# A change to a kernel

A Trainium2 kernel in Tile. Each change is traced through the code before it is run; then its result is given, and at the end why.

## The inputs

From the reference program:

~~~python
D_MODEL = 1024
BATCH = 1
SEQ = 1024
DEPTH = 1
D_FF = 2816
CONV_K = 4
CHUNK = 64
EPS = 1e-6
GDN_HEADS = 8
GDN_HEAD_DIM = 128
GDN_W = GDN_HEADS * GDN_HEAD_DIM
SSM_HEADS = 16
SSM_HEAD_DIM = 64
SSM_GROUPS = 2
SSM_STATE = 128
SSM_W = SSM_HEADS * SSM_HEAD_DIM
SSM_BC_W = 2 * SSM_GROUPS * SSM_STATE
MIX_W = GDN_W + SSM_W
IN_W = 4 * GDN_W + 2 * GDN_HEADS + 2 * SSM_W + SSM_BC_W + SSM_HEADS
DT_MIN = 0.001
DT_MAX = 0.1
A_MIN = 1.0
A_MAX = 16.0
kernel_name = "hybrid_gdn_mamba2_macaron"
_drawn_inputs = setup_inputs
def setup_inputs(seed: int = 0) -> dict:
    key = jax.random.key(seed)
    ks = jax.random.split(key, 23)
    f32 = jnp.float32
    def dense(k, shape, fan_in):
        return jax.random.normal(k, shape, f32) * (fan_in ** -0.5)
    def gain(k, shape):
        return 1.0 + 0.02 * jax.random.normal(k, shape, f32)
    def dt_bias(k, n):
        dt = jnp.exp(jax.random.uniform(k, (DEPTH, n), f32, math.log(DT_MIN), math.log(DT_MAX)))
        return dt + jnp.log(-jnp.expm1(-dt))
    def a_log(k, n):
        return jnp.log(jax.random.uniform(k, (DEPTH, n), f32, A_MIN, A_MAX))
    return {
        "x": jax.random.normal(ks[0], (BATCH, SEQ, D_MODEL), f32),
        "ffn1_norm": gain(ks[1], (DEPTH, D_MODEL)),
        "ffn1_w_gate": dense(ks[2], (DEPTH, D_MODEL, D_FF), D_MODEL),
        "ffn1_w_up": dense(ks[3], (DEPTH, D_MODEL, D_FF), D_MODEL),
        "ffn1_w_down": dense(ks[4], (DEPTH, D_FF, D_MODEL), D_FF),
        "mix_norm": gain(ks[5], (DEPTH, D_MODEL)),
        "w_in": dense(ks[6], (DEPTH, D_MODEL, IN_W), D_MODEL),
        "gdn_conv_w": dense(ks[7], (DEPTH, CONV_K, 3 * GDN_W), CONV_K),
        "gdn_a_log": a_log(ks[8], GDN_HEADS),
        "gdn_dt_bias": dt_bias(ks[9], GDN_HEADS),
        "gdn_norm_w": gain(ks[10], (DEPTH, GDN_HEAD_DIM)),
        "ssm_conv_w": dense(ks[11], (DEPTH, CONV_K, SSM_W + SSM_BC_W), CONV_K),
        "ssm_conv_b": 0.02 * jax.random.normal(ks[12], (DEPTH, SSM_W + SSM_BC_W), f32),
        "ssm_a_log": a_log(ks[13], SSM_HEADS),
        "ssm_dt_bias": dt_bias(ks[14], SSM_HEADS),
        "ssm_d": 1.0 + 0.1 * jax.random.normal(ks[15], (DEPTH, SSM_HEADS), f32),
        "ssm_norm_w": gain(ks[16], (DEPTH, SSM_W)),
        "w_out": dense(ks[17], (DEPTH, MIX_W, D_MODEL), MIX_W),
        "ffn2_norm": gain(ks[18], (DEPTH, D_MODEL)),
        "ffn2_w_gate": dense(ks[19], (DEPTH, D_MODEL, D_FF), D_MODEL),
        "ffn2_w_up": dense(ks[20], (DEPTH, D_MODEL, D_FF), D_MODEL),
        "ffn2_w_down": dense(ks[21], (DEPTH, D_FF, D_MODEL), D_FF),
        "final_norm": gain(ks[22], (D_MODEL,)),
    }
def setup_inputs(seed=0):
    import zlib
    import numpy as np
    out = dict(_drawn_inputs(seed))
    spreads = {}
    factors = {'ffn1_norm': 5.068,
     'mix_norm': 2.769,
     'gdn_norm_w': 53.665,
     'ssm_conv_b': 19.326,
     'ssm_norm_w': 119.6,
     'ffn2_norm': 28.744,
     'final_norm': 22.579,
     'ssm_d': 39.44}
    for name, (base, spread) in spreads.items():
        noise = np.random.default_rng([zlib.crc32(name.encode()), seed]).standard_normal(out[name].shape)
        drawn = base * np.exp(spread * noise) if base else spread * noise
        out[name] = jnp.asarray(drawn.astype(out[name].dtype))
    for name, factor in factors.items():
        out[name] = (out[name] * factor).astype(out[name].dtype)
    return out
~~~

## The kernel

This version passes the check below. Parts that the changes do not touch are left out, as marked.

~~~python
from contextlib import ExitStack, nullcontext
import numpy as np
import concourse.bacc as bacc
import concourse.bass as bass
import concourse.tile as tile
from concourse import bass_utils, mybir
from concourse._compat import with_exitstack
from concourse.masks import make_identity
F32 = mybir.dt.float32
F32R = mybir.dt.float32r
I32 = mybir.dt.int32
BF16 = mybir.dt.bfloat16
AF = mybir.ActivationFunctionType
ALU = mybir.AluOpType
AX = mybir.AxisListType
PSUM = bass.MemoryType.PSUM
DRAM = bass.MemoryType.DRAM
P = 128
L = 1024
D = 1024
NB = L // P
NK = D // P
D_FF = 2816
NF2 = D_FF // 256
EPS = 1e-6
GH = 8
SH = 16
NG = GH + SH
DOWN_STEPS = [(i, min(2, NF2 - i)) for i in range(0, NF2, 2)]
COL_Q, COL_K, COL_V, COL_GZ = 0, 1024, 2048, 3072
COL_BA = 4096
COL_SZ = 4112
COL_XS = 5136
COL_B = 6160
COL_C = 6416
COL_DT = 6672
NEG = -1.0e30
@with_exitstack
def kernel_body(
    ctx: ExitStack, tc: tile.TileContext,
    x, ffn1_norm, ffn1_w_gate, ffn1_w_up, ffn1_w_down, mix_norm, w_in,
    gdn_conv_w, gdn_a_log, gdn_dt_bias, gdn_norm_w,
    ssm_conv_w, ssm_conv_b, ssm_a_log, ssm_dt_bias, ssm_d, ssm_norm_w, w_out,
    ffn2_norm, ffn2_w_gate, ffn2_w_up, ffn2_w_down, final_norm, out,
):
    nc = tc.nc
    V, A, G, T = nc.vector, nc.scalar, nc.gpsimd, nc.tensor
    ps = ctx.enter_context(tc.tile_pool(name="ps", bufs=1, space=PSUM))
    dram = ctx.enter_context(tc.tile_pool(name="dram", bufs=1, space=DRAM))
    const = ctx.enter_context(tc.tile_pool(name="const", bufs=1))
    wp = ctx.enter_context(tc.tile_pool(name="wp", bufs=2))
    ha = ctx.enter_context(tc.tile_pool(name="ha", bufs=1, reuse_waits="tile"))
    PS_BUFS = {"pj": 3, "mx": 2, "sc": 2, "oo": 1}
    def psum(tag):
        return ps.tile([P, 512], F32, name="ps_" + tag, tag=tag, bufs=PS_BUFS[tag])
    x_v = x[0].rearrange("(b p) d -> p b d", p=P)
    out_v = out[0].rearrange("(b p) d -> p b d", p=P)
    x_scr = dram.tile([P, NB, D], F32, name="x_scr")
    z_scr = [dram.tile([P, L], F32, name=f"z_scr{i}") for i in range(GH)]
# ... lines 60 to 66 stand in the diff
    ident = const.tile([P, P], F32, name="ident")
    make_identity(nc, ident)
    triu = const.tile([P, P], F32, name="triu")
    G.memset(triu, 1.0)
    G.affine_select(out=triu, in_=triu, compare_op=ALU.is_ge, fill=0.0, base=0,
                    pattern=[[1, P]], channel_multiplier=-1)
    ones = const.tile([P, P], F32, name="ones")
    G.memset(ones, 1.0)
    cols = const.tile([P, 96 + 48 + 12 + 9 + 24], F32, name="cols")
    cw_g = cols[:, 0:96].rearrange("p (t c) -> p t c", t=4)
    cw_s = cols[:, 96:144].rearrange("p (t c) -> p t c", t=4)
    cb_s = cols[:, 144:156]
    nw = cols[:, 156:165]
    nrm = [cols[:, 165 + 8 * i:173 + 8 * i] for i in range(3)]
    def load_cols(pool):
        st = pool.tile([96, P], F32, name="colst", tag="q")
        st2 = pool.tile([93, P], F32, name="colst2", tag="q")
        G.dma_start(out=st, in_=gdn_conv_w[0].rearrange("t (c p) -> (t c) p", p=P))
        G.dma_start(out=st2[0:48], in_=ssm_conv_w[0].rearrange("t (c p) -> (t c) p", p=P))
        G.dma_start(out=st2[48:60], in_=ssm_conv_b[0].rearrange("(c p) -> c p", p=P))
        G.dma_start(out=st2[60:61], in_=gdn_norm_w)
        G.dma_start(out=st2[61:69], in_=ssm_norm_w[0].rearrange("(c p) -> c p", p=P))
        for i, w in enumerate((ffn1_norm, mix_norm, ffn2_norm)):
            G.dma_start(out=st2[69 + 8 * i:77 + 8 * i], in_=w[0].rearrange("(c p) -> c p", p=P))
        pc = psum("mx")
        T.transpose(pc[:, 0:96], st, ident[0:96, 0:96])
        last = T.transpose(pc[:, 96:189], st2, ident[0:93, 0:93])
        return last, V.tensor_copy(cols, pc[:, 0:189])
    def rsqrt_into(pool, y, v, tag):
        n = v.shape[1]
        V.tensor_scalar(out=y.bitcast(I32), in0=v.bitcast(I32), scalar1=-0.5,
                        scalar2=1597463007.0, op0=ALU.mult, op1=ALU.add)
        t = pool.tile([P, n], F32, name="rs_t", tag=tag)
        for _ in range(3):
            V.scalar_tensor_tensor(out=t, in0=y, scalar=-0.5, in1=v, op0=ALU.mult, op1=ALU.mult)
            V.tensor_tensor(out=t, in0=t, in1=y, op=ALU.mult)
            V.scalar_tensor_tensor(out=y, in0=t, scalar=1.5, in1=y, op0=ALU.add, op1=ALU.mult)
    def mm3(o, wh, wl, mh, ml, first, last):
        T.matmul(o, lhsT=wh, rhs=mh, start=first, stop=False)
        T.matmul(o, lhsT=wh, rhs=ml, start=False, stop=False)
        T.matmul(o, lhsT=wl, rhs=mh, start=False, stop=last)
    def wsplit(pool, st, tag):
        sh = list(st.shape)
        hi = pool.tile(sh, F32R, name="whi" + tag, tag="whi" + tag)
        lo = pool.tile(sh, F32R, name="wlo" + tag, tag="wlo" + tag)
        for j in range(2):
            if sh[1] < NK:
                n = sh[1] // 2
                sl = (slice(None), slice(j * n, (j + 1) * n))
# ... lines 116 to 120 left out
    def load_cols_w(w, c0, c1=None):
        st = wp.tile([P, NK, 256], F32, name="wst", tag="wst")
        wv = w.rearrange("(k p) c -> p k c", p=P)
        if c1 is None:
            nc.sync.dma_start(out=st, in_=wv[:, :, c0:c0 + 256])
        else:
            nc.sync.dma_start(out=st[:, :, 0:P], in_=wv[:, :, c0:c0 + P])
# ... lines 128 to 145 left out
    def normalise(half, pool, xt, tags=None, jtag=None):
# ... lines 147 to 150 left out
        for i in range(4):
# ... lines 152 to 162 left out
            xns.append(xn)
        return xns
    def normalise_pairs(pool, xt, jtag):
        junk = ha.tile([P, 2, D], BF16, name="junk2", tag=jtag)
        sums = [pool.tile([P, 2], F32, name="ss") for _ in range(2)]
# ... lines 168 to 245 left out
    A_GROUPS = ((3, 2, 1, 5), (4, 7, 6))
    def a_load(w, p):
        raw = wp.tile([P, NK, 256], F32, name="wst", tag="wst")
        nc.sync.dma_start(out=raw, in_=w.rearrange("(k p) c -> p k c", p=P)[:, :, p * 256:(p + 1) * 256])
        return raw
    def a_ops(pool, *prods):
        hi = wp.tile([P, 4, 4, P], F32R, name="ah", tag="whi")
        lo = wp.tile([P, 4, 4, P], F32R, name="al", tag="wlo")
        for i, (raw, m, ops) in enumerate(prods):
            a11, a12 = raw[:, 0:4, 0:P], raw[:, 4:8, 0:P]
            a21, a22 = raw[:, 0:4, P:2 * P], raw[:, 4:8, P:2 * P]
# ... lines 257 to 288 left out
    def gate_up_all(pool, H, w_gate, w_up, scr, raws, ops, last, work, tail, side):
# ... lines 290 to 293 left out
        def next_load():
            raws.pop(0)
            if loads:
                pn, wn = loads.pop(0)
                raws.append(a_load(wn, pn))
# ... lines 299 to 302 left out
                for st in ops:
                    prod(H, st["c12"], st, 5, False)
        s12, s21 = (wtile(True, name) for name in ("sg12", "sg21"))
        nxt = [{}]
        def gated(o, bank, j):
            if j == 0:
                return A.activation(out=o, in_=bank, func=AF.Silu)
            return V.tensor_tensor(out=o, in0=bank, in1=o, op=ALU.mult)
        with tc.issue_after(last[0].ins), tc.issue_after(last[1].ins):
            for j, st in enumerate(ops):
                q, pp = st["m3"], st["m2"]
                V.tensor_tensor(out=q, in0=q, in1=pp, op=ALU.subtract)
                V.tensor_tensor(out=pp, in0=st["c21"], in1=q, op=ALU.add)
                V.tensor_tensor(out=pp, in0=pp, in1=st["c12"], op=ALU.subtract)
                if j == 0:
                    gated(s12, st["c12"], 0)
                    silu = gated(s21, st["c21"], 0)
                    grp = a_ops(pool, *((raws[0], m, nxt[0]) for m in A_GROUPS[0]))
        with tc.issue_after(silu.ins), tc.issue_after(grp[0].ins), tc.issue_after(grp[1].ins):
            grp = a_ops(pool, *((raws[0], m, nxt[0]) for m in A_GROUPS[1]))
        next_load()
        with tc.issue_after(grp[1].ins):
            gated(s12, ops[1]["c12"], 1)
            gated(s21, ops[1]["c21"], 1)
            for st in ops:
                V.tensor_tensor(out=st["m2"], in0=st["m7"], in1=st["m2"], op=ALU.add)
                V.tensor_tensor(out=st["m6"], in0=st["m6"], in1=st["m3"], op=ALU.add)
        for st in ops:
            open_bank(H, st, "c1", 1, None, "sc")
        def first_hid(after):
            with tc.issue_after(after[1].ins):
                for j, st in enumerate(ops):
                    pp, r = st["m2"], st["m6"]
                    V.tensor_tensor(out=pp, in0=st["c1"], in1=pp, op=ALU.add)
                    V.tensor_tensor(out=r, in0=st["c1"], in1=r, op=ALU.add)
                    if j == 0:
                        A.activation(out=pp, in_=pp, func=AF.Silu)
                        A.activation(out=r, in_=r, func=AF.Silu)
                        s11, s22 = pp, r
                V.tensor_tensor(out=s11, in0=pp, in1=s11, op=ALU.mult)
                V.tensor_tensor(out=s22, in0=r, in1=s22, op=ALU.mult)
                hid_store(work, scr, 0, s12, s22, s11, s21)
        sg = None
        for i, (p, w) in enumerate(todo):
            if i < 2:
                continue
            gate = w is w_gate
            st = nxt.pop(0)
# ... lines 351 to 357 stand in the diff
                    if i == 2 and grp == 0:
                        first_hid(made)
                elif tail:
                    tail.pop(0)()
                if raws and grp == 1:
                    next_load()
            def wt(name):
                return wtile(gate, name)
            open_bank(H, st, "c12", 3, pool.tile([P, 512], F32, name="m3", tag="q"))
            open_bank(H, st, "c21", 2, wt("m2"))
            open_bank(H, st, "c11", 1, wt("m1"))
            q, pp, r = st["m3"], st["m2"], st["m1"]
            V.tensor_tensor(out=q, in0=q, in1=pp, op=ALU.subtract)
            V.tensor_tensor(out=r, in0=r, in1=q, op=ALU.add)
            prod(H, st["c12"], st, 5, False)
            prep(0)
            prod(H, st["c21"], st, 4, False)
            V.tensor_tensor(out=pp, in0=st["c21"], in1=q, op=ALU.add)
            V.tensor_tensor(out=pp, in0=pp, in1=st["c12"], op=ALU.subtract)
            if gate:
                s12, s21 = wt("sg12"), wt("sg21")
                A.activation(out=s12, in_=st["c12"], func=AF.Silu)
                A.activation(out=s21, in_=st["c21"], func=AF.Silu)
            else:
                s11, s12, s21, s22 = sg
                V.tensor_tensor(out=s12, in0=st["c12"], in1=s12, op=ALU.mult)
                V.tensor_tensor(out=s21, in0=st["c21"], in1=s21, op=ALU.mult)
            prod(H, st["c11"], st, 7, False)
            V.tensor_tensor(out=pp, in0=st["c11"], in1=pp, op=ALU.add)
            open_bank(H, st, "c22", 6, None)
            prep(1)
            V.tensor_tensor(out=r, in0=st["c22"], in1=r, op=ALU.add)
            if gate:
                A.activation(out=pp, in_=pp, func=AF.Silu)
                A.activation(out=r, in_=r, func=AF.Silu)
                sg = pp, s12, s21, r
            else:
                V.tensor_tensor(out=s11, in0=pp, in1=s11, op=ALU.mult)
                V.tensor_tensor(out=s22, in0=r, in1=s22, op=ALU.mult)
                hid_store(work, scr, p, s12, s22, s11, s21)
    HID_OPS = {1: (0, 3, ALU.add), 2: (2, 3, ALU.add), 3: (0,), 4: (3,), 5: (0, 1, ALU.add),
               6: (2, 0, ALU.subtract), 7: (1, 3, ALU.subtract)}
    W_OPS = {1: (0, 3, ALU.add), 2: (0,), 3: (1, 3, ALU.subtract), 4: (2, 0, ALU.subtract), 5: (3,),
             6: (0, 1, ALU.add), 7: (2, 3, ALU.add)}
    DOWN_ORDER = (3, 2, 5, 4, 1, 6, 7)
    BANKS_A, BANKS_B = ("pj", "pj", "pj", "oo"), ("sc", "sc", "mx", "mx")
    def hid_store(work, scr, p, *blk):
        for m in DOWN_ORDER:
            x, *y = HID_OPS[m]
            t = blk[x]
            if y:
                t = work.tile([P, 512], F32, name="hs", tag="hs", bufs=5)
                V.tensor_tensor(out=t, in0=blk[x], in1=blk[y[0]], op=y[1])
            i = p - p % 2
            nc.sync.dma_start(out=scr[m, i][:, p - i], in_=t)
    class Down:
        def __init__(self, w_down, scr, tail):
            self.tail = tail
            self.wv = w_down.rearrange("(p j r) d -> r j p d", j=2, r=P)
            self.scr = scr
            self.todo = [(m, i, n) for m in DOWN_ORDER for i, n in DOWN_STEPS]
            self.ready, self.cnt = [], 0
            self.keep = {}
            self.side = iter(())
        def block(self, m, blk, i, n, raw):
            first, tags = {0: (2, ("h3", "h4", "h5")), 3: (3, ("h0", "h1", "h2"))}.get(blk, (None, None))
            if first is None or m == 7:
                t = raw[:, 0:n]
            else:
                if m == first and i % 4 == 0:
                    self.keep[blk, i // 4] = ha.tile([P, 2, 2, 512], F32, name=f"keep{blk}", tag=tags[i // 4])
                t = self.keep[blk, i // 4][:, i % 4 // 2, 0:n]
                if m != first:
                    return t
# ... lines 432 to 438 stand in the diff
            m, i, n = self.todo.pop(0)
            c, self.cnt = self.cnt, self.cnt + 1
            raw = wp.tile([P, 2, 2, 512], F32, name="wst", tag="wst")
            x, *y = W_OPS[m]
            src = self.block(m, x, i, n, raw[:, 0])
            other = self.block(m, y[0], i, n, raw[:, 1]) if y else None
            hraw = hbp[0].tile([P, 2, 512], F32, name="hraw", tag=f"b{3 + c % 3}")
            nc.sync.dma_start(out=hraw[:, 0:n], in_=self.scr[m, i])
            if y:
                V.tensor_tensor(out=raw[:, 0, 0:n], in0=src, in1=other, op=y[1])
                src = raw[:, 0, 0:n]
            w = wp.tile([P, 2, 2, 512], F32R, name="wd", tag=("whi", "wlo")[c % 2])
            th = "b3" if self.tail > 3 and not self.todo else f"b{c % 3}"
            h = hbp[0].tile([P, 2, 2, 512], F32R, name="hid", tag=th)
            split(h[:, 0, 0:n], h[:, 1, 0:n], hraw[:, 0:n])
            self.last = split(w[:, 0, 0:n], w[:, 1, 0:n], src)
            self.ready.append((h, w, n))
    def down_all(dtmp, xt, x_src, dn, before_last, first_done, early, done):
        def temps(name, pool, tags):
            ts = [pool.tile([P, 2, 512], F32, name=name, tag=tag) for tag in tags]
            return [ts[i // 2][:, i % 2] for i in range(4)]
        def product(bank, h, w, n, i, first, last):
            bs = slice(i * P, (i + 1) * P)
            for k in range(n):
                hh, hl, wh, wl = h[:, 0, k, bs], h[:, 1, k, bs], w[:, 0, k], w[:, 1, k]
                T.matmul(bank, lhsT=hh, rhs=wh, start=first and k == 0, stop=False, skip_group_check=True)
                T.matmul(bank, lhsT=hh, rhs=wl, start=False, stop=False, skip_group_check=True)
                m = T.matmul(bank, lhsT=hl, rhs=wh, start=False, stop=last and k == n - 1, skip_group_check=True)
            return m
        def acc(o, bank, other=None, scale=0.5):
            V.scalar_tensor_tensor(out=o, in0=bank, scalar=scale, in1=o if other is None else other,
                                   op0=ALU.mult, op1=ALU.add)
        def half(ts):
            return [xt[4 - 4 * (ts // 2) + i][:, ts % 2 * 512:(ts % 2 + 1) * 512] for i in range(4)]
        x11, x12, x21, x22 = (half(ts) for ts in range(4))
        fresh = {3: "A", 2: "B", 1: "A", 6: "B"}
        cur = {}
        end = len(DOWN_STEPS) - 1
        for m in DOWN_ORDER:
            if m == 2:
                for b in range(NB):
                    nc.sync.dma_start(out=xt[b], in_=x_src[:, b])
            if m in fresh:
                cur[fresh[m]] = [psum(t) for t in (BANKS_A if fresh[m] == "A" else BANKS_B)]
            banks = cur["A" if m in (3, 5, 1, 7) else "B"]
            steps = []
            for s, (_, n) in enumerate(DOWN_STEPS):
                h, w, _ = dn.ready.pop(0)
                dn.prep()
                if m == 7 and not dn.todo and before_last:
                    before_last.pop()()
                steps.append((h, w, n, s))
                if m == 7 and end - dn.tail < s < end:
                    continue
                for i in range(4):
                    with tc.issue_after(mm.ins) if i and len(steps) > 1 else nullcontext():
                        for h, w, n, z in steps:
                            mm = product(banks[i], h, w, n, i, m in fresh and z == 0, z == end)
                    if m == 7 and s == end:
                        acc(x11[i], banks[i])
                        done(i)
                steps = []
            if m == 3:
                m3 = temps("m3", dtmp, ("m0", "m1"))
                for i in range(4):
                    A.mul(out=m3[i], in_=banks[i], mul=0.5)
            elif m == 2:
                m2 = temps("m2", ha, ("h6", "h7"))
                for i in range(4):
                    A.mul(out=m2[i], in_=banks[i], mul=0.5)
                    V.tensor_tensor(out=m3[i], in0=m3[i], in1=m2[i], op=ALU.subtract)
            elif m == 5:
                for i in range(4):
                    acc(m2[i], banks[i], m3[i], -0.5)
                    acc(x12[i], banks[i])
                    V.tensor_tensor(out=x11[i], in0=x11[i], in1=m2[i], op=ALU.add)
                    V.tensor_tensor(out=x22[i], in0=x22[i], in1=m3[i], op=ALU.add)
            elif m == 4:
                for i in range(4):
                    acc(x11[i], banks[i])
                    acc(x21[i], banks[i])
            elif m == 1:
                for i in range(4):
                    acc(x22[i], banks[i])
            elif m == 6:
                for i in range(4):
                    acc(x22[i], banks[i])
                first_done()
                for i in range(4):
                    early(i)
    win = w_in[0]
    w_seq = []
    for un in range(4):
        if un % 2 == 0:
# ... lines 533 to 540 stand in the diff
            w_ready.append(load_cols_w(win, *w_seq.pop(0)))
    def next_w():
# ... lines 543 to 556 stand in the diff
                parts = [raws.part(dt) for dt in (F32R, F32R)]
                split(*parts, src)
                for i, t in enumerate(parts):
                    nc.sync.dma_start(out=wu_scr[c][:, IN_ORDER.index(m), i], in_=t.bitcast(F32))
            def summed(x, y, op):
                t = raws.tmp.tile([P, 512], F32, name="wsum", tag="m2f")
                V.tensor_tensor(out=t, in0=x, in1=y, op=op)
                return t
            yield
            unit(1, a11)
            yield
            unit(2, a12)
            yield
            unit(4, a22)
            s1 = summed(a21, a22, ALU.add)
            yield
            unit(5, s1)
            yield
            s2 = summed(s1, a11, ALU.subtract)
            unit(6, s2)
            yield
            unit(3, summed(a12, s2, ALU.subtract))
            yield
            unit(7, summed(a11, a21, ALU.subtract))
    class RawPool:
        def __init__(self, pool, tmp, parts):
            self.pool, self.tmp, self.parts = pool, tmp, parts
        def tile(self, shape, dt, name):
            return self.pool.tile(shape, dt, name=name)
        def part(self, dt):
            if self.parts:
                return self.pool.tile([P, 512], dt, name="wunit", bufs=4)
            return self.tmp.tile([P, 512], dt, name="wunit", tag="q")
    gates_w = []
    def load_gates_w():
        gw = wp.tile([P, NK, 64], F32R, name="gw", tag="wst")
        gates_w.append(gw)
        st = wp.tile([P, NK, 32], F32, name="gst", tag="wst")
        wv = win.rearrange("(k p) c -> p k c", p=P)
        nc.sync.dma_start(out=st[:, :, 0:16], in_=wv[:, :, COL_BA:COL_BA + 16])
        nc.sync.dma_start(out=st[:, :, 16:32], in_=wv[:, :, COL_DT:COL_DT + 16])
        A.copy(out=gw[:, :, 0:32], in_=st)
        V.tensor_tensor(out=gw[:, :, 32:64], in0=st, in1=gw[:, :, 0:32].bitcast(F32), op=ALU.subtract)
    def ffn_pools(c):
        hbp[:] = [c.enter_context(tc.tile_pool(name="hb", bufs=1, reuse_waits="tile"))]
        return c.enter_context(tc.tile_pool(name="np", bufs=1, reuse_waits="tile"))
    class NormPool:
        def __init__(self, pool):
            self.pool = pool
        def tile(self, shape, dt, name, tag=None, bufs=None):
            tag = tag or name
            return self.pool.tile(shape, dt, name=name, tag=tag, bufs=bufs or (4 if tag == "q" else 2))
    def start_rest(pool, H, w_gate, w_up, raws, ops):
        def f(n):
            if n == 0:
                first_products(pool, H, ops)
            a_start(pool, raws, ops, 2 + n)
            if n == 1:
                raws[:] = [a_load(w, 1) for w in (w_gate, w_up)]
        return f
    def gate_up_phase(n, npool, H, w_gate, w_up, w_down, raws, ops, last):
        dn = Down(w_down, hid_scr[n], (2, 4)[n])
        with tc.tile_pool(name=f"work{n}", bufs=1, side="right", reuse_waits="tile") as work:
# ... lines 620 to 627 stand in the diff
        H = {}
        with tc.tile_pool(name="x1", bufs=1, side="right", reuse_waits="tile") as xp, \
                tc.tile_pool(name="keep", bufs=1, side="right", reuse_waits="tile") as kp:
            xt = blocks(xp, "xt")
            for b in range(4):
                nc.sync.dma_start(out=xt[b], in_=x_v[:, b])
            last_t, cols_in = load_cols(npool)
            raws = [a_load(ffn1_w_gate[0], 0), a_load(ffn1_w_up[0], 0)]
            for b in range(4, NB):
                nc.sync.dma_start(out=xt[b], in_=x_v[:, b])
            ops = [{}, {}]
            x0, last = normalise_pairs(npool, xt, "h6")
            with tc.issue_after(last.ins), tc.issue_after(cols_in.ins):
                a_start(npool, raws, ops, 0)
            r11, r22 = (kp.tile([P, 4, 512], F32, name=f"keepx{i}") for i in range(2))
            with tc.issue_after(last_t.ins):
                b_first(npool, x0, nrm[0], H, r11)
            x1 = normalise(1, npool, xt, jtag="h7")
            a_start(npool, raws, ops, 1)
            last = b_second(npool, x0, x1, nrm[0], H, r11, r22,
                     start_rest(npool, H, ffn1_w_gate[0], ffn1_w_up[0], raws, ops))
        dn = gate_up_phase(0, npool, H, ffn1_w_gate[0], ffn1_w_up[0], ffn1_w_down[0], raws, ops, last)
        xp = c1.enter_context(tc.tile_pool(name="x1b", bufs=1, side="right", reuse_waits="tile"))
        xt = blocks(xp, "xtb")
        h2 = []
        def norm_first():
            h2.extend(new_ht())
            for b in range(4):
                nc.sync.dma_start(out=x_scr[:, b], in_=xt[b])
            norm_ht(0, normalise(0, npool, xt), nrm[1], *h2)
        ss = const.tile([P, 8], F32, name="ss2")
        xns = []
        def square(i, dh):
            junk = npool.tile([P, 512], BF16, name="junk", tag="q")
            A.activation(out=junk, in_=xt[4 + i][:, dh * 512:(dh + 1) * 512], func=AF.Square,
                         accum_out=ss[:, 4 * dh + i:4 * dh + i + 1])
        def norm_second(i):
            square(i, 0)
            nc.sync.dma_start(out=x_scr[:, 4 + i], in_=xt[4 + i])
            if i % 2 == 0:
                return
            v = npool.tile([P, 2], F32, name="ssv")
            V.tensor_tensor(out=v, in0=ss[:, i - 1:i + 1], in1=ss[:, 3 + i:5 + i], op=ALU.add)
            V.tensor_scalar(out=v, in0=v, scalar1=1.0 / D, scalar2=EPS, op0=ALU.mult, op1=ALU.add)
            r = npool.tile([P, 2], F32, name="rstd")
            rsqrt_into(npool, r, v, "rst")
            xn = hbp[0].tile([P, 2, D], F32, name="xn", tag=("b3", "b0")[i // 2])
            A.mul(out=xn[:, 0], in_=xt[3 + i], mul=r[:, 0:1])
            V.tensor_scalar(out=xn[:, 1], in0=xt[4 + i], scalar1=r[:, 1:2], scalar2=None, op0=ALU.mult)
            xns.extend((xn[:, 0], xn[:, 1]))
            if i == 3:
                h2.append(norm_ht(1, xns, nrm[1], *h2))
# ... lines 680 to 682 left out
        with tc.tile_pool(name="dtmp0", bufs=1, reuse_waits="tile") as dtmp, \
                tc.tile_pool(name="side", bufs=1, reuse_waits="tile") as sp:
            dn.side = win_units(RawPool(sp, npool, False), range(UP_CHUNKS, len(wu_scr)))
# ... lines 686 to 688 left out
    gp = cm.enter_context(tc.tile_pool(name="gates", bufs=1, reuse_waits="tile"))
# ... lines 690 to 702 left out
    def conv_taps(pre, cw, c, dst):
        for t in range(3):
            V.scalar_tensor_tensor(out=dst, in0=pre[:, t:t + L], scalar=cw[:, t, c:c + 1], in1=dst,
                                   op0=ALU.mult, op1=ALU.add)
    def conv_silu(pool, w, j, cw, c, dst, bias=None, between=None):
        pre = gp.tile([P, 1028], F32, name="pre")
        G.memset(pre[:, 0:3], 0.0)
        for half in range(2):
# ... lines 711 to 713 left out
            A.copy(out=pre[:, 3 + half * 512:3 + (half + 1) * 512], in_=p)
            A.mul(out=dst[:, half * 512:(half + 1) * 512], in_=p, mul=cw[:, 3, c:c + 1])
        conv_taps(pre, cw, c, dst)
# ... lines 717 to 720 left out
    beta = gp.tile([P, NB, GH], F32, name="beta")
# ... lines 722 to 725 left out
    negeg = gp.tile([P, NB, GH], F32, name="negeg")
# ... lines 727 to 737 left out
    with tc.tile_pool(name="gtmp", bufs=1, side="right", reuse_waits="tile") as tp:
        bias = tp.tile([P, NG], F32, name="gbias")
        nc.sync.dma_start(out=bias[:, 0:GH], in_=gdn_dt_bias[0].partition_broadcast(P))
        nc.sync.dma_start(out=bias[:, GH:NG], in_=ssm_dt_bias[0].partition_broadcast(P))
        alog = tp.tile([P, NG], F32, name="alog")
        gw = gates_w[0]
        nc.sync.dma_start(out=alog[:, 0:GH], in_=gdn_a_log[0].partition_broadcast(P))
        nc.sync.dma_start(out=alog[:, GH:NG], in_=ssm_a_log[0].partition_broadcast(P))
# ... lines 746 to 765 left out
        e1 = tp.tile([P, NB, GH], F32, name="e1")
        A.activation(out=e1, in_=gt[:, :, 0:GH], func=AF.Exp, scale=-1.0)
# ... lines 768 to 770 left out
        V.tensor_tensor(out=av, in0=gt[:, :, GH:32],
# ... lines 772 to 788 left out
        V.tensor_copy(dtn, sp[:, :, GH:NG])
# ... lines 790 to 806 left out
        A.activation(out=negeg, in_=gc[:, :, 0:GH], func=AF.Exp)
        V.tensor_scalar(out=negeg, in0=negeg, scalar1=-1.0, scalar2=None, op0=ALU.mult)
        V.tensor_tensor(out=dxe, in0=dtn, in1=wend[:, :, GH:NG], op=ALU.mult)
# ... lines 810 to 819 left out
    def token_sums(pool, sq, dst):
# ... lines 821 to 826 left out
        scr = dram.tile([4, 256], F32, name="row_scr", bufs=2)
# ... lines 828 to 855 left out
    tt = cs_.enter_context(tc.tile_pool(name="tokens", bufs=1, side="right", reuse_waits="tile"))
    rstd_g = []
    for un in range(4):
        grp = un // 2
        if un % 2 == 0:
            if grp > 0:
                wa = next_w()
                bt = gp.tile([P, L], F32, name="bt", tag="xst", bufs=2)
                conv_silu(s1, wa, 0, cw_s, 8 + grp, bt, bias=cb_s[:, 8 + grp:9 + grp])
            ct = s1.tile([P, L], F32, name="ct")
            conv_silu(s1, wa, 1, cw_s, 10 + grp, ct, bias=cb_s[:, 10 + grp:11 + grp])
# ... lines 867 to 882 left out
        for j in range(2):
# ... lines 884 to 886 left out
            xst.append(xs_t)
# ... lines 888 to 894 left out
        for b0 in range(0, NB, 2):
# ... lines 896 to 901 left out
            for name, lst, sc in (("xdt", xdts, bc2(dtn, b0)), ("xe", xes, bc2(dxe, b0))):
# ... lines 903 to 905 left out
                lst.append(t)
        sts = [None]
        def state():
# ... lines 909 to 914 left out
            else:
                for i in range(4):
                    hh = GH + 4 * un + i
# ... lines 918 to 920 left out
            sts.append(sn)
        def decays(b):
            md = s2p.tile([P, 4, 2, P], F32, name="md", bufs=4)
            bs2 = slice(b * P, (b + 2) * P)
            nc.sync.dma_start(out=md, in_=g_scr[GH + 4 * un:GH + 4 * un + 4, bs2]
# ... lines 926 to 931 left out
            for i in range(4):
                hh = GH + 4 * un + i
# ... lines 934 to 940 left out
        for b0 in range(0, NB, 4):
# ... lines 942 to 952 left out
            def inter(n, c, *heads):
                b, py, _, cte, _ = pairs[n]
# ... lines 955 to 961 left out
            with tc.issue_after(first.ins):
                inter(1, 1, 1, 2, 3)
                inter(1, 0, 0, 1, 2, 3)
                for b, py, md, _, _ in reversed(pairs):
# ... lines 966 to 970 left out
            for b, py, *_ in pairs:
# ... lines 972 to 984 left out
        if un % 2 == 1:
            sv = const.tile([P, NB], F32, name=f"sv{grp}")
            token_sums(s1, sq, sv)
            V.tensor_scalar(out=sv, in0=sv, scalar1=1.0 / 512.0, scalar2=EPS, op0=ALU.mult, op1=ALU.add)
            rg = const.tile([P, NB], F32, name=f"rg{grp}")
            rsqrt_into(gp, rg, sv, "rst")
            rstd_g.append(rg)
    cs_.close()
    def out_load(grp):
        nat = natp.tile([P, NB, 256], F32, name="nat")
        nc.sync.dma_start(out=nat, in_=mix_scr[grp])
        zg = natp.tile([P, 2, L], F32, name="zg")
        for j in range(2):
            nc.sync.dma_start(out=zg[:, j], in_=z_scr[2 * grp + j])
# ... lines 999 to 1025 left out
    def out_start():
        out_bufs.append([ha.tile([P, 2, D], F32, name="xa", tag=f"h{i}") for i in range(4)])
        out_bufs.append([ha.tile([P, 2, L], F32R, name="mtt", tag=f"h{i + 4}") for i in range(4)])
        ready0.append(group_prep(0))
    units = []
    def unit_load(s):
        if s < 7 * len(wu_scr):
            c, i = divmod(s, 7)
            u = slots[s % 4]
            nc.sync.dma_start(out=u.bitcast(F32), in_=wu_scr[c][:, i])
            units.append((s, u))
# ... lines 1037 to 1054 left out
        unit_prod(x, 2, False)
        A.copy(out=d0[:, lo], in_=x)
        unit_prod(y, 7, False)
        z = psum("pj")
        unit_prod(z, 5, True)
        A.copy(out=d1[:, hi], in_=z)
        V.tensor_tensor(out=d1[:, hi], in0=y, in1=d1[:, hi], op=ALU.add)
        unit_prod(z, 3, False)
        V.tensor_tensor(out=d0[:, hi], in0=z, in1=d0[:, hi], op=ALU.add)
        unit_prod(y, 4, False)
        A.copy(out=d1[:, lo], in_=y)
    def conv_from(pre, c, dst):
        A.mul(out=dst, in_=pre[:, 3:3 + L], mul=cw_g[:, 3, c:c + 1])
        conv_taps(pre, cw_g, c, dst)
        A.activation(out=dst, in_=dst, func=AF.Silu)
    def first_token_tiles():
        H_IN[7] = []
        for i, tag in enumerate(("nat", "zg")):
            t = natp.tile([P, 4, 512], F32R, name="t3", tag=tag)
            nc.sync.dma_start(out=t.bitcast(F32), in_=t_scr[7][:, i])
            H_IN[7].append([t[:, k] for k in range(4)])
    def token_tile(m):
        H_IN[m] = []
        for i, tag in enumerate(("whi", "wlo")):
            t = wp.tile([P, 4, 512], F32R, name=f"t{m}", tag=tag)
            nc.sync.dma_start(out=t.bitcast(F32), in_=t_scr[m][:, i])
            H_IN[m].append([t[:, k] for k in range(4)])
    def first_units():
        for i in range(2):
            t = wp.tile([P, 2, 2, 512], F32R, name="wunits", tag="wst")
            slots.extend(t[:, j] for j in range(2))
        for s in range(4):
            unit_load(s)
    def other_token_tiles():
        for m, k0, j in ((1, 0, 0), (2, 4, 0), (3, 4, 1), (4, 0, 1)):
            H_IN[m] = [[hsl(t, k0 + k, slice(j * 512, (j + 1) * 512)) for k in range(4)] for t in (hhi, hlo)]
        for i, t in enumerate((hhi, hlo)):
            for j in range(2):
                nc.sync.dma_start(out=t[j][:, :, 512:L].bitcast(F32), in_=t_scr[4][:, i, 2 * j:2 * j + 2])
        token_tile(5)
    slots, H_IN = [], {}
    cn = ExitStack()
    natp = cn.enter_context(tc.tile_pool(name="natp", bufs=1, side="right", reuse_waits="tile"))
    first_token_tiles()
    with ExitStack() as cg:
        g1 = cg.enter_context(tc.tile_pool(name="gdn1", bufs=1, reuse_waits="tile"))
        g2 = cg.enter_context(tc.tile_pool(name="gdn2", bufs=2, reuse_waits="tile"))
        for h in range(GH):
            hl = h % 2
# ... lines 1104 to 1116 stand in the diff
                for half in (1, 0):
# ... lines 1118 to 1125 stand in the diff
                    G.memset(t[:, 0:3], 0.0)
                chunk(pre[0][:, 3:3 + L], pre[1][:, 3:3 + L])
                conv_from(pre[0], h, qt)
                conv_from(pre[1], 8 + h, kt)
                pre = gp.tile([P, 1028], F32, name="pre")
                G.memset(pre[:, 0:3], 0.0)
                zc = g1.tile([P, L], F32, name="zc", tag="zc")
                chunk(pre[:, 3:3 + L], zc)
                conv_from(pre, 16 + h, vt_)
                A.activation(out=zc, in_=zc, func=AF.Silu)
            nc.sync.dma_start(out=z_scr[h], in_=zc)
            if h == GH - 1:
                out_start()
            qe = g2.tile([P, L], F32, name="qe")
            dt = g2.tile([P, NB, P], F32, name="dt")
            nc.sync.dma_start(out=dt, in_=g_scr[h].rearrange("(b t) -> b t", b=NB).partition_broadcast(P))
            A.activation(out=qe, in_=dt.rearrange("p b t -> p (b t)"), func=AF.Exp)
            causal(dt, (NB,))
            for b in range(NB):
                A.activation(out=dt[:, b], in_=dt[:, b], func=AF.Exp, bias=ngc[:, b, h:h + 1])
            V.tensor_tensor(out=qe, in0=qe, in1=qt, op=ALU.mult)
            u = g2.tile([P, NB, P], F32, name="u")
            tk = g2.tile([P, NB], F32, name="tk")
            br2 = g2.tile([P, NB], F32, name="br2")
            for b0 in range(0, NB, 2):
                pg = psum("mx")
                b2 = slice(b0, b0 + 2)
                for i in range(2):
                    bs = slice((b0 + i) * P, (b0 + i + 1) * P)
                    T.matmul(pg[:, i * 256:i * 256 + P], lhsT=kt[:, bs], rhs=kt[:, bs], start=True, stop=True)
                    T.matmul(pg[:, i * 256 + P:(i + 1) * 256], lhsT=kt[:, bs], rhs=qt[:, bs],
                             start=True, stop=True)
                    jd = g1.tile([P, P], BF16, name="jd")
                    V.scalar_tensor_tensor(out=jd, in0=pg[:, i * 256:i * 256 + P], scalar=1.0, in1=ident,
                                           op0=ALU.mult, op1=ALU.mult,
                                           accum_out=tk[:, b0 + i:b0 + i + 1])
                V.tensor_scalar(out=tk[:, b2], in0=tk[:, b2], scalar1=EPS, scalar2=None, op0=ALU.add)
                V.reciprocal(out=br2[:, b2], in_=tk[:, b2])
                V.tensor_tensor(out=br2[:, b2], in0=br2[:, b2], in1=beta[:, b2, h], op=ALU.mult)
                for i in range(2):
                    V.scalar_tensor_tensor(out=u[:, b0 + i], in0=pg[:, i * 256:i * 256 + P],
                                           scalar=br2[:, b0 + i:b0 + i + 1], in1=dt[:, b0 + i],
                                           op0=ALU.mult, op1=ALU.mult)
                V.tensor_tensor(out=dt[:, b2],
                                in0=pg.rearrange("p (i c) -> p i c", i=2)[:, :, P:2 * P],
                                in1=dt[:, b2], op=ALU.mult)
            fs_u = dram.tile([4, NB, 32, 32], F32, name="fs_u", bufs=2)
            for j in range(4):
                js = slice(32 * j, 32 * j + 32)
# ... lines 1175 to 1186 left out
            for half in range(2):
                pt = psum("mx")
                for i in range(4):
                    b = half * 4 + i
                    T.transpose(pt[:, i * P:(i + 1) * P], vt_[:, b * P:(b + 1) * P], ident)
# ... lines 1192 to 1194 left out
            fs_x = dram.tile([4, NB, 32, 32], F32, name="fs_x", bufs=2)
# ... lines 1196 to 1304 left out
    xp2 = c2.enter_context(tc.tile_pool(name="x2", bufs=1, side="right", reuse_waits="tile"))
# ... lines 1306 to 1332 left out
    def pair_prep(n, g, ms, loaded=None):
# ... lines 1334 to 1338 left out
        ms.append(m)
# ... lines 1340 to 1396 left out
    xp2 = ctx.enter_context(tc.tile_pool(name="x2b", bufs=1, side="right", reuse_waits="tile"))
# ... lines 1398 to 1400 left out
    def finish_first():
        wrow = ha.tile([P, D], F32, name="wrow", tag="h7")
        rows.append(wrow)
# ... lines 1404 to 1407 left out
        rows.append(r)
# ... lines 1409 to 1435 left out
    with tc.tile_pool(name="dtmp1", bufs=1, reuse_waits="tile") as dtmp:
# ... lines 1437 to 1456 left out
~~~

## The check

Each version is built for the chip and then run in the instruction-level simulator with its race detector on. The run must end, and the outputs must be finite and agree with the reference within bounds. A version can fail by a data race, a semaphore race, a deadlock, NaN or inf, wrong values, a read of memory that it has not written, or a refusal by the build. The simulator fills memory that was never written with NaN and refuses most reads of bytes that still belong to an earlier tile. Tile gives a tile its slot at its first write; tiles of one tag take their slots in the order in which the code first writes them, while other ready work may be reordered; a deadlock over slots is found when the kernel is built. The race detector takes semaphore waits and drains, with what follows from them, as order. Queue order serves between TensorE's matmuls and transposes, except in the row-tile case below; on another engine it does not order a compute instruction's write after an earlier compute instruction's read, whatever the distance. It also counts as data races, when nothing orders them, two engines on one PSUM bank and 32-partition quadrant, reads included; two matmuls from different row tiles of one tiling mode into one bank and quadrant; and two Pool instructions in which different Q7 cores both read or both write the same 16 partitions, the cores being counted from each operand's start partition. A wait on an engine's compute instruction covers its earlier compute instructions. Most reads of SBUF or PSUM bytes last written under another tensor's name are refused, padding included.

## Change 1, to the kernel above

~~~diff
--- before.py
+++ after.py
@@ -60,7 +60,7 @@
     hid_scr = [{(m, i): dram.tile([P, c, 512], F32, name=f"hid_scr{n}_{m}_{i}")
                 for m in range(1, 8) for i, c in DOWN_STEPS} for n in range(2)]
     g_scr = dram.tile([NG, L], F32, name="g_scr")
-    wu_scr = [dram.tile([P, 7, 2, 512], F32, name=f"wu_scr{i}") for i in range(2 * GH - 2)]
+    wu_scr = [dram.tile([P, 7, 2, 512], F32, name=f"wu_scr{i}") for i in range(2 * (GH - 4))]
     t_scr = {m: dram.tile([P, 2, 4, 512], F32, name=f"t_scr{m}") for m in (4, 5, 6, 7)}
     mix_scr = [dram.tile([P, NB, 256], F32, name=f"mix_scr{i}") for i in range(4)]
     ssm_scr = [dram.tile([P, 2, L], F32, name=f"ssm_scr{i}") for i in range(4)]
@@ -351,7 +351,7 @@
             if i + 1 < len(todo):
                 nxt.append({})
             def prep(grp):
-                if grp or i % 4 == 2:
+                for _ in range(2 if i % 8 == 7 else 1):
                     next(side, None)
                 if nxt:
                     made = a_ops(pool, *((raws[0], m, nxt[0]) for m in A_GROUPS[grp]))
@@ -432,7 +432,7 @@
             nc.sync.dma_start(out=t, in_=self.wv[:, blk // 2, i:i + n, blk % 2 * 512:(blk % 2 + 1) * 512])
             return t
         def prep(self):
-            for _ in range(1 + self.cnt % 2):
+            if self.cnt % 2:
                 next(self.side, None)
             if not self.todo:
                 return
@@ -533,8 +533,9 @@
             w_seq.append((COL_B + un // 2 * P, COL_C + un // 2 * P))
         w_seq.append((COL_XS + un * 256, None))
         w_seq.append((COL_SZ + un * 256, None))
-    w_seq.append((COL_Q, COL_K))
-    w_seq.append((COL_V, COL_GZ))
+    for h in range(4):
+        w_seq.append((COL_Q + h * P, COL_K + h * P))
+        w_seq.append((COL_V + h * P, COL_GZ + h * P))
     w_ready = []
     def prefetch():
         if w_seq:
@@ -543,14 +544,14 @@
         w = w_ready.pop(0)
         prefetch()
         return w
-    UP_CHUNKS = 6
+    NESTED, UP_CHUNKS = 4, 6
     IN_ORDER = (1, 6, 2, 7, 5, 3, 4)
     win_v = win.rearrange("(k p) c -> p k c", p=P)
     def win_units(raws, chunks):
         for c in chunks:
             raw = raws.tile([P, 2, NK, P], F32, name="wraw")
             for j, c0 in enumerate(((COL_Q, COL_K), (COL_V, COL_GZ))[c % 2]):
-                nc.sync.dma_start(out=raw[:, j], in_=win_v[:, :, c0 + (c // 2 + 1) * P:c0 + (c // 2 + 2) * P])
+                nc.sync.dma_start(out=raw[:, j], in_=win_v[:, :, c0 + (c // 2 + NESTED) * P:c0 + (c // 2 + NESTED + 1) * P])
             a11, a12, a21, a22 = (raw[:, j, 4 * i:4 * i + 4].rearrange("p k c -> p (k c)")
                                   for j in range(2) for i in range(2))
             def unit(m, src):
@@ -620,8 +621,6 @@
             with tc.tile_pool(name=f"side{n}", bufs=1, reuse_waits="tile") as sp:
                 side = win_units(RawPool(sp, npool, True), range(UP_CHUNKS)) if n == 0 else iter(())
                 gate_up_all(npool, H, w_gate, w_up, hid_scr[n], raws, ops, last, work, [dn.prep, dn.prep], side)
-                for _ in side:
-                    pass
         return dn
     with ExitStack() as c1:
         npool = NormPool(ffn_pools(c1))
@@ -1104,13 +1103,14 @@
             qt = gp.tile([P, L], F32, name="qt", tag="xst", bufs=2)
             kt = g2.tile([P, L], F32, name="kt", bufs=3)
             vt_ = g1.tile([P, L], F32, name="vt_")
-            if h == 0:
+            if h < NESTED:
                 wa = next_w()
                 conv_silu(g1, wa, 0, cw_g, h, qt)
                 conv_silu(g1, wa, 1, cw_g, 8 + h, kt)
                 wa = next_w()
-                first_units()
-                token_tile(6)
+                if h == NESTED - 1:
+                    first_units()
+                    token_tile(6)
                 pre = gp.tile([P, 1028], F32, name="pre")
                 G.memset(pre[:, 0:3], 0.0)
                 zc = g1.tile([P, L], F32, name="zc", tag="zc")
@@ -1118,8 +1118,9 @@
                     ts = slice(half * 512, (half + 1) * 512)
                     A.copy(out=pre[:, 3 + half * 512:3 + (half + 1) * 512], in_=proj_half(*wa, 0, half))
                     A.activation(out=zc[:, ts], in_=proj_half(*wa, 1, half), func=AF.Silu)
-                conv_from(pre, 16, vt_)
-                other_token_tiles()
+                conv_from(pre, 16 + h, vt_)
+                if h == NESTED - 1:
+                    other_token_tiles()
             else:
                 pre = [gp.tile([P, 1028], F32, name="pre"), g1.tile([P, 1028], F32, name="pre2")]
                 for t in pre:
~~~

### Trace

1. The diff, hunk by hunk.
 - `wu_scr`: 2*GH-2 = 14 DRAM tiles become 2*(GH-4) = 8.
 - `gate_up_all.prep`: the number of `next(side)` calls per call changes to 1, or 2 when i % 8 == 7.
 - `Down.prep`: `1 + cnt % 2` side steps become one step on odd cnt.
 - `w_seq`: two direct column loads become eight, for heads 0 to 3 (tags `wst`, `whi`, `wlo`).
 - `NESTED = 4`, and the column index in `win_units` uses it.
 - `gate_up_phase`: the loop `for _ in side: pass` goes.
 - GDN head loop: `h == 0` becomes `h < NESTED`; `first_units`, `token_tile(6)` and `other_token_tiles` run only at h = 3; `conv_from(pre, 16 + h, vt_)`.

2. Is `wu_scr` indexed in range?
 - The writers are `win_units(..., range(UP_CHUNKS))`, chunks 0-5, and `range(UP_CHUNKS, len(wu_scr))`, now chunks 6-7. Together these are all eight.
 - The reader is `unit_load` with `s < 7 * len(wu_scr)`, so s = 0..55, giving c = 0..7.
 - Heads 4-7 take two `chunk` calls each, which is 8 chunks.
 - The body that turns `units` into products is partly left out; the printed `units.append((s, u))` ties each unit to s rather than to h.
 - Columns: c = 0 gives c0 + 4*128 to 5*128, head 4. c = 7 gives c//2 = 3, so 7*128 to 8*128, head 7, ending at 1024 inside its section. Even chunks are Q,K and odd chunks V,GZ, matching the two `chunk` calls of the `else` branch.

3. With the drain removed, are chunks 0-5 all written before `side` is abandoned?
 - Each chunk has seven `yield`s: before units 1, 2, 4, 5, 6, 3 and 7. Call 1 loads chunk 0. Call 8 runs unit 7 of chunk 0 and loads chunk 1. Call 43 runs unit 7 of chunk 5 and ends the generator. So 43 calls are needed.
 - `todo` is built in left-out lines. Eleven column pairs for gate and up, `i < 2` skipped for the pair already in hand, and a two-entry `tail` used when `nxt` is empty agree with 22 entries.
 - So i runs from 2 to 21, with `prep(0)` and `prep(1)` each. i = 2..6 makes 10 calls; i = 7 makes 4, total 14; i = 8..14 reaches 28; i = 15 reaches 32; i = 16..21 reaches 44.
 - The 43rd call falls in `prep(0)` of i = 21, and the 44th gets the default None. All 42 units are emitted with one call to spare, inside the `side` pool's scope.

4. Does the slower `Down.prep` still finish chunks 6 and 7?
 - They need 2*7 + 1 = 15 calls.
 - `todo` holds 7 * 6 = 42 steps. The two `tail` preps raise cnt to 2, while `self.side` is still `iter(())`, so the one at cnt = 1 does nothing harmful.
 - `down_all` calls `dn.prep()` 42 times, at cnt 2, 3, ..., 41, then 42 twice. Odd values 3..41 give 20 calls. The 15th is at cnt = 31.
 - Twenty exceeds 15, so no unit of chunk 6 or 7 is missing. The second `Down` keeps its empty iterator.

5. Can more frequent side steps deadlock over slots?
 - In gate/up, `parts` is true: `wunit` has four slots in `sp`, each freed by its store to DRAM; `wraw` is one slot, reloaded after unit 7 of the previous chunk has read it.
 - `wsum` uses tag `m2f`, with two slots by `NormPool`. s1 is read by unit 5 and by the s2 subtraction; s2 is read by unit 6 and the next sum. With only these tiles, s2 takes the second slot while s1 is live, and the third sum takes s1's slot.
 - Suppose `wtile` shares `m2f` with an `m2` tile. Then s2 may have to wait for that tile's last read. Those readers, the bank combinations and products with the Silu value, take nothing from s1 or s2 directly, so as ready work they can proceed ahead of the blocked write, unless they need an `m2` tile of the same tag that is first written after it. The printed tags alone close no cycle, but gate and up `m2` tiles both sharing `m2f` could. `wtile` itself is left out.
 - In `Down`, side parts use tag `q` with four slots, and are now requested less often.

6. Eight `w_seq` entries: do the rotations hold?
 - `next_w` pops one prepared weight and calls `prefetch` for the next. h = 0 pops Q,K and then V,GZ; h = 1 pops the next pair; h = 3 pops the last, with `w_seq` then empty.
 - Two `whi`/`wlo` slots hold the current and the following pair. The older pair's readers, projections already issued, stand earlier and do not need the new load.
 - `load_cols_w(c0, c1)` places 128 columns in each half of `wst`. The largest start is COL_GZ + 3*128 = 3456, within range.

7. At h = 3, `first_units` takes both `wst` slots after the last `next_w`, so no later direct load competes. `token_tile(6)` takes the slots of Q,K, whose projections have been issued; `token_tile(5)` inside `other_token_tiles` takes those of V,GZ after its projections. This is the sequence that stood at h = 0, with nothing in `wp` between.

8. Are the activations intact for heads 1-3?
 - `other_token_tiles` overwrites `t[j][:, :, 512:L]` of `hhi` and `hlo` with `t_scr[4]`. Every direct projection reads the original halves.
 - The overwrite is now after `conv_from(pre, 16 + h, vt_)` of h = 3, the last direct projection. Tile orders the DMA after those reads.
 - `H_IN` and `slots` are first used at h = 4, after they are filled. `H_IN[7]` stays in `natp` until head 7; `out_start` at h = 7 still follows that head's chunks.

9. Per-head buffers and indices.
 - `conv_silu(..., 8 + h, kt)` and `conv_from(pre, 16 + h, vt_)` reach columns 11 and 19 of 24.
 - Both halves of `zc` are written by ScalarE before the store to `z_scr[h]`; `pre[:, 0:3]` is zeroed by Pool, and 3..1026 filled by the two copies. Every read byte has a writer under its name.
 - `qt`, `kt`, `pre`, `vt_` and `zc` come from the same tags for every head, so repetition waits on ordinary releases.
 - The direct path's PSUM reads are on ScalarE, and its matmul outputs come from `proj_half`, whose body is left out. The Trainium skill's PSUM page says two engines on one bank and quadrant at once is an error; Tile serialises engines on the same PSUM tile, and nothing here adds an untracked access.

10. Weighing.
 - The riskiest point is the missing drain: the reads of `wu_scr[5]` rest on 44 calls against 43, which step 3 closes. `Down` has 20 against 15.
 - The overwrite of `hhi`/`hlo` is closed by `if h == NESTED - 1`.
 - Heads 1-3 change from recombined products to direct ones, giving the same projections.
 - Left-out `wtile` and `todo` leave a small doubt. The forecast is that the version passes.

Verdict before the run: it passes the check (chance of passing: 86 in 100).

### Result

The version passed the check. It also gave the right result on a Trainium2 chip.

## Why change 1 passed

A near version produced NaN or inf:

~~~text
NonfiniteError: wu_scr3_166 has 131072 nan elements, 100%
~~~

From that version to this one:

~~~diff
--- before.py
+++ after.py
@@ -352,5 +352,5 @@
                 nxt.append({})
             def prep(grp):
-                if grp or i % 4 == 2:
+                for _ in range(2 if i % 8 == 7 else 1):
                     next(side, None)
                 if nxt:
~~~

The easiest place to break is the deleted `for _ in side: pass`: chunks 0 to 5 reach `wu_scr` only through calls of `next(side, None)`. Each chunk of `win_units` yields seven times, so six chunks need 43 calls. The left-out `todo` appears to hold 22 entries (11 pairs, gate and up). With i from 2 to 21, `for _ in range(2 if i % 8 == 7 else 1):` makes 40 calls plus 2 extra at i = 7 and 2 at i = 15, so 44.

The near version kept `if grp or i % 4 == 2:`. That gives 20 calls from `prep(1)` and 5 from `prep(0)` (i = 2, 6, 10, 14, 18), 25 in all. Call 22 finishes chunk 2 and loads chunk 3; calls 23 to 25 run units 1, 2 and 4 of chunk 3. By `IN_ORDER`, unit 6 is the slice at index 1 and was never stored. `unit_load` reads slice 0, then slice 1: 128 × 2 × 512 = 131072 elements, exactly the message's count, all NaN, in `wu_scr3`. The deciding rule comes from the code together with the check's statement that unwritten memory holds NaN: every unit must be emitted before its generator is dropped.

The trace in hindsight. The forecast was right. Step 3 decided it, with 43 calls needed against 44 made; the recount agrees. Step 4's 20 calls against 15 also holds. Step 3 inferred `todo` from a left-out list, and the near message fits the same 22 entries, since 25 calls leave chunk 3 at units 1, 2 and 4. Step 5 guessed that `wtile` might share `m2f`; the pass shows that no slot deadlock arises, though not which tag `wtile` uses. Steps 2, 8 and 9 leaned on left-out product and `proj_half` lines, whose outcome the correct result on the chip supports.

To carry over. When a loop that drains a generator is removed, count the generator's yields over all its chunks and the calls that remain, and confirm that every store is emitted before the generator is abandoned.
